# A change to a kernel

A Trainium2 kernel in Tile. Each change is traced through the code before it is run; then its result is given, and at the end why.

## The reference

~~~python
import numpy as np
def setup_inputs():
    N, E, D = 512, 65536, 1024
    return {
        "features": np.random.randn(N, D).astype(np.float32),
        "src": np.random.randint(0, N, size=(E,)).astype(np.int64),
        "dst": np.random.randint(0, N, size=(E,)).astype(np.int64),
        "w": np.random.randn(D, D).astype(np.float32),
    }
def reference(features, src, dst, w):
    N, D = features.shape
    src_feat = features[src]
    msg = src_feat @ w
    out = np.zeros((N, D), dtype=np.float32)
    np.add.at(out, dst, msg)
    return out.astype(np.float32)
import numpy as _np_drawn
_drawn = setup_inputs
def setup_inputs():
    _np_drawn.random.seed(125018694)
    return _drawn()
~~~

## The kernel

This version passes the check below.

~~~python
from contextlib import ExitStack
import concourse.bass as bass
import concourse.tile as tile
from concourse import bass_utils, mybir
from concourse._compat import with_exitstack
from concourse.masks import make_identity
F32 = mybir.dt.float32
F16 = mybir.dt.float16
BF16 = mybir.dt.bfloat16
F8 = mybir.dt.float8e5
F8E4 = mybir.dt.float8e4
I32 = mybir.dt.int32
I16 = mybir.dt.int16
Alu = mybir.AluOpType
Act = mybir.ActivationFunctionType
DR = mybir.MatmulPerfMode.DoubleRow
P = 128
N = 512
D = 1024
E = 65536
NT = E // P
NS = N // P
ND = D // P
LANES = 4
KR = 32
KU = 29
BK = 4
BT = LANES * BK
NB = NT // BT
NG = NT // LANES
WD, WS = 64, 32
NW = WS + WD
FAR = -(2.0 ** 32)
UNIT = 2.0 ** 14
CHUNKS = (32, 64, 96, 160, 160)
def count_in_full(ctx, tc, sb, ring, psum, raw, f_sb, w_sb, ident, out):
    nc = tc.nc
    ft_sb = sb.tile([P, ND, NS, P], F16, name="ft_sb")
    h_sb = sb.tile([P, NS, D], F16, name="h_sb")
    for i in range(NS):
        ps = psum.tile([P, ND, P], F16, name="ft_ps", tag="bank")
        for m in range(ND):
            nc.tensor.transpose(ps[:, m, :], f_sb[:, i, m * P : (m + 1) * P], ident[:])
        nc.vector.tensor_copy(ft_sb[:, :, i, :], ps[:])
        for h in range(2):
            ps = psum.tile([P, 512], F32, name="h_ps", tag="bank")
            for m in range(ND):
                nc.tensor.matmul(
                    ps[:], ft_sb[:, m, i, :], w_sb[:, m, h * 512 : (h + 1) * 512], start=(m == 0), stop=(m == ND - 1)
                )
            nc.vector.tensor_copy(h_sb[:, i, h * 512 : (h + 1) * 512], ps[:])
    keys = sb.tile([P, 2, NT], I16, name="keys")
    low = sb.tile([P, NT], I16, name="low")
    nc.vector.tensor_copy(keys[:, 1, :], raw[:, 0, :, 0])
    nc.vector.tensor_copy(low[:], raw[:, 1, :, 0])
    nc.vector.tensor_scalar(keys[:, 0, :], low[:], 384, None, op0=Alu.bitwise_and)
    nc.vector.tensor_scalar(low[:], low[:], 127, None, op0=Alu.bitwise_and)
    half = sb.tile([P, 2, NT], I16, name="half")
    nc.vector.tensor_scalar(half[:, 0, :], low[:], 1, None, op0=Alu.logical_shift_right)
    nc.vector.tensor_scalar(half[:, 1, :], low[:], 1, 6, op0=Alu.bitwise_and, op1=Alu.logical_shift_left)
    for a in range(2):
        nc.vector.tensor_tensor(keys[:, 0, :], keys[:, 0, :], half[:, a, :], op=Alu.add)
    W = 4
    wide = sb.tile([P, N], I16, name="wide")
    nc.gpsimd.iota(wide[:], pattern=[[1, N]], base=0, channel_multiplier=0)
    zero = sb.tile([P, N], BF16, name="zero")
    nc.vector.memset(zero[:], 0.0)
    full = [psum.tile([P, N], F32, name=f"full{i}", tag="bank") for i in range(NS)]
    for i in range(NS):
        nc.tensor.matmul(full[i][:], zero[:, 0:P], zero[:], start=True, stop=False, skip_group_check=True)
    key = sb.tile([P, 2, W], I16, name="key")
    hot = sb.tile([P, 2, W, N], BF16, name="hot")
    with tc.For_i(0, NT, W) as t:
        nc.vector.tensor_copy(key[:, 0, :], keys[:, 0, bass.ds(t, W)])
        nc.vector.tensor_copy(key[:, 1, :], keys[:, 1, bass.ds(t, W)])
        for a in range(2):
            nc.vector.tensor_tensor(
                hot[:, a],
                wide[:].unsqueeze(1).broadcast_to([P, W, N]),
                key[:, a].unsqueeze(2).broadcast_to([P, W, N]),
                op=Alu.is_equal,
            )
        for u in range(W):
            for i in range(NS):
                nc.tensor.matmul(
                    full[i][:], hot[:, 0, u, i * P : (i + 1) * P], hot[:, 1, u, :],
                    start=False, stop=False, skip_group_check=True,
                )
    whole = sb.tile([P, N], I32, name="whole")
    part = sb.tile([P, N], I32, name="part")
    c16 = sb.tile([P, 2, NS, N], F16, name="c16")
    for i in range(NS):
        nc.tensor.matmul(full[i][:], zero[:, 0:P], zero[:], start=False, stop=True, skip_group_check=True)
        nc.vector.tensor_copy(whole[:], full[i][:])
        nc.vector.tensor_scalar(part[:], whole[:], 255, None, op0=Alu.bitwise_and)
        nc.vector.tensor_copy(c16[:, 0, i, :], part[:])
        nc.vector.tensor_scalar(part[:], whole[:], 8, None, op0=Alu.logical_shift_right)
        nc.vector.tensor_copy(c16[:, 1, i, :], part[:])
    for b in range(NS):
        o_sb = ring.tile([P, D], F32, name="o_full", tag="o_sb")
        for h in range(2):
            ps = [psum.tile([P, 512], F32, name=f"part_ps{a}", tag="bank") for a in range(2)]
            for a in range(2):
                for i in range(NS):
                    nc.tensor.matmul(
                        ps[a][:], c16[:, a, i, b * P : (b + 1) * P], h_sb[:, i, h * 512 : (h + 1) * 512],
                        start=(i == 0), stop=(i == NS - 1),
                    )
            o = o_sb[:, h * 512 : (h + 1) * 512]
            nc.vector.tensor_copy(o, ps[0][:])
            nc.vector.scalar_tensor_tensor(o, ps[1][:], 256.0, o, op0=Alu.mult, op1=Alu.add)
        nc.sync.dma_start(out[b * P : (b + 1) * P, :], o_sb[:])
@with_exitstack
def kernel_body(
    ctx: ExitStack,
    tc: tile.TileContext,
    features: bass.AP,
    src: bass.AP,
    dst: bass.AP,
    w: bass.AP,
    out: bass.AP,
):
    nc = tc.nc
    sb = ctx.enter_context(tc.tile_pool(name="sb", bufs=1))
    ring = ctx.enter_context(tc.tile_pool(name="ring", bufs=4))
    acc = ctx.enter_context(tc.tile_pool(name="acc", bufs=1, space=bass.MemoryType.PSUM))
    psum = ctx.enter_context(tc.tile_pool(name="psum", bufs=7, space=bass.MemoryType.PSUM))
    def bank(name, dtype=F32, cols=512):
        return psum.tile([P, cols], dtype, name=name, tag="bank")
    order = ExitStack()
    order.enter_context(tc.manual_schedule())
    v = nc.vector
    raw = sb.tile([P, 2, NT, 4], I16, name="raw")
    src_v = src.rearrange("(p j) -> p j", p=P)
    dst_v = dst.rearrange("(p j) -> p j", p=P)
    for lo, hi in ((0, 32), (32, 128), (128, NT)):
        nc.sync.dma_start(raw[:, 0, lo:hi], dst_v[:, lo:hi].bitcast(I16))
        nc.sync.dma_start(raw[:, 1, lo:hi], src_v[:, lo:hi].bitcast(I16))
    f_sb = sb.tile([P, NS, D], F16, name="f_sb")
    w_sb = sb.tile([P, ND, D], F16, name="w_sb")
    def load_f(a):
        nc.gpsimd.dma_start(
            f_sb[64 * a : 64 * a + 64], features.rearrange("(i q a) d -> a q i d", i=NS, a=2)[a]
        )
    def load_w(h):
        nc.gpsimd.dma_start(
            w_sb[:, 4 * h : 4 * h + 4, :],
            w[512 * h : 512 * h + 512, :].rearrange("(m p) d -> p m d", p=P),
        )
    lane_row = sb.tile([P, 1], I16, name="lane_row")
    nc.gpsimd.iota(lane_row[:], pattern=[[0, 1]], base=0, channel_multiplier=1)
    ident = sb.tile([P, P], F16, name="ident")
    make_identity(nc, ident[:])
    ones = sb.tile([P, 1], F32, name="ones")
    nc.gpsimd.memset(ones[:], 1.0)
    feats = [sb.tile([P, max(CHUNKS) // BK, KR, BK], BF16, name=f"feat{a}") for a in range(2)]
    for a in range(2):
        nc.gpsimd.memset(feats[a][:, :, KU:KR, :], 0.0)
    blank = sb.tile([P, 512], BF16, name="blank")
    v.memset(blank[:], 0.0)
    junk = bank("junk")
    def warm(n):
        for _ in range(n):
            nc.tensor.matmul(junk[:], blank[:, 0:P], blank[:], start=True, stop=True)
    wkey = sb.tile([P, 3, 3], I16, name="wkey")
    codes = sb.tile([P, 3, KR], BF16, name="codes")
    code_t = sb.tile([P, 3, KR], BF16, name="code_t")
    v.memset(codes[:], 0.0)
    for j in range(2):
        v.tensor_scalar(
            wkey[:, :, j], lane_row[:].broadcast_to([P, 3]), 2 * j, 3,
            op0=Alu.logical_shift_right, op1=Alu.bitwise_and,
        )
    v.tensor_scalar(wkey[:, 0, 2:3], lane_row[:], 4, 1, op0=Alu.logical_shift_right, op1=Alu.bitwise_and)
    v.tensor_scalar(wkey[:, 1, 2:3], wkey[:, 0, 2:3], 2.0, None, op0=Alu.add)
    v.tensor_copy(wkey[:, 2, 2:3], wkey[:, 0, 2:3])
    def code(o, keys, k):
        v.tensor_scalar(o, keys, float(k), FAR, op0=Alu.not_equal, op1=Alu.mult)
    for k in range(4):
        code(codes[:, 0:2, k : k + 17 : 8], wkey[:, 0:2, :], k)
        code(codes[:, 2, 4 + k : 13 + k : 8], wkey[:, 2, 0:2], k)
        code(codes[:, 2, 20 + k : 21 + k], wkey[:, 2, 2:3], k % 2)
        v.memset(codes[:, 0:2, 24 + k : 25 + k], 60.0 * 256.0 ** k)
    v.memset(codes[:, 2, 28:29], 1.0)
    v.transpose(code_t[:].rearrange("p g w -> p (g w)"), codes[:].rearrange("p g r -> p (g r)"))
    warm(9)
    x16 = sb.tile([P, 2, NT], I16, name="x16")
    odd = sb.tile([P, NT], I16, name="odd")
    field = sb.tile([P, NT], I16, name="field")
    byte = sb.tile([P, NT], BF16, name="byte")
    todo = []
    ready = [0]
    credit = [0.0]
    def do():
        op, ns, z = todo.pop(0)
        op()
        credit[0] -= ns
        ready[0] = z or ready[0]
    def spend(ns):
        credit[0] += ns
        while todo and credit[0] >= todo[0][1]:
            do()
    def need(z):
        while ready[0] < z:
            do()
            credit[0] = max(credit[0], 0.0)
    def then(op, n, rate, z=None):
        todo.append((op, 70 + n * rate, z))
    def bits(o, x, sh, m, n):
        then(lambda: v.tensor_scalar(o, x, sh, m, op0=Alu.logical_shift_right, op1=Alu.bitwise_and), n, 0.26)
    def mac(o, a, s, b, n):
        then(lambda: v.scalar_tensor_tensor(o, a, s, b, op0=Alu.mult, op1=Alu.add), n, 1.04)
    dig = sb.tile([P, 4, 2, NT], I16, name="dig")
    rows = sb.tile([P, NG, P], BF16, name="rows")
    def prep(a, lo, n):
        c = slice(lo, lo + n)
        z = (lo + n) // BK
        feat = feats[a % 2][:, 0 : n // BK]
        def by4(x):
            return x.rearrange("p (g t) -> p g t", t=BK)
        def hot4(k):
            then(lambda: v.tensor_scalar(
                feat[:, :, k : k + 25 : 4, :].rearrange("p g j t -> p j g t"),
                dig[:].rearrange("p j a c -> p (j a) c")[:, 0:7, c].rearrange("p j (g t) -> p j g t", t=BK),
                float(k), None, op0=Alu.is_equal), 7 * n, 0.26)
        then(lambda: v.tensor_copy(x16[:, :, c], raw[:, :, c, 0]), 2 * n, 1.04)
        x, xd, xs = x16[:, :, c], x16[:, 0, c], x16[:, 1, c]
        bits(field[:, c], xs, 7, 3, n)
        bits(odd[:, c], xd, 0, 1, n)
        bits(dig[:, 0, :, c], x, 3, 3, 2 * n)
        mac(field[:, c], odd[:, c], 4.0, field[:, c], n)
        bits(dig[:, 1, :, c], x, 5, 3, 2 * n)
        then(lambda: v.tensor_scalar(byte[:, c], field[:, c], 12.0, 4.0, op0=Alu.mult, op1=Alu.add), n, 0.26)
        bits(dig[:, 2, 0, c], xd, 7, 3, n)
        bits(dig[:, 2, 1, c], xs, 0, 1, n)
        bits(dig[:, 3, :, c], x, 1, 3, 2 * n)
        for k in range(4):
            hot4(k)
        mac(feat.bitcast(I16)[:, :, 28, :], by4(dig[:, 3, 1, c]), 1024.0, by4(byte[:].bitcast(I16)[:, c]), n)
        def turn(g0, g1):
            then(lambda: v.transpose(
                rows[:, g0:g1, :].rearrange("p g e -> p (g e)").bitcast(I32),
                feat[:, g0 - lo // BK : g1 - lo // BK].rearrange("p g r t -> p (g r t)").bitcast(I32)
                .rearrange("p (g r t) -> p g t r", r=KR, t=2),
            ), 16 * 4 * (g1 - g0), 1.04, g1)
        for g0 in range(lo // BK, z, 8):
            turn(g0, min(g0 + 8, z))
    hot = [None] * NB
    def score(b):
        ps = [psum.tile([P, BK, NW], F32, name=f"score{l}", tag="bank", padded_shape=[P, BK, 128]) for l in range(LANES)]
        for k in range(BK):
            for l in range(LANES):
                r = slice(KR * l, KR * l + KU)
                nc.tensor.matmul(
                    ps[l][:, k, :], rows[r, b * BK + k, :], code_t[r].rearrange("r g w -> r (g w)"), start=True, stop=True
                )
        return ps
    def clip(b, ps):
        hot[b] = [ring.tile([P, BK, NW], I32, name=f"hot{l}", tag="hot", bufs=16) for l in range(LANES)]
        for l in range(LANES):
            if l in (() if b < 6 else (1, )):
                v.tensor_scalar(hot[b][l][:], ps[l][:], 0.0, None, op0=Alu.max)
            else:
                nc.scalar.activation(hot[b][l][:], ps[l][:], Act.Relu)
        spend((1400 if b < 6 else 800))
    cnt = acc.tile([P, 256], F32, name="cnt", tag="cnt", padded_shape=[P, 512])
    def count(b):
        for l in range(LANES):
            o8 = hot[b][l][:].rearrange("p k w -> p (k w)").bitcast(F8).rearrange("p (k c) -> p k c", k=BK)
            for k in range(0, BK, 2):
                nc.tensor.matmul(
                    cnt[:],
                    o8[:, k : k + 2, 4 * WD : 4 * NW],
                    o8[:, k : k + 2, 0 : 4 * WD],
                    start=(b == 0 and l == 0 and k == 0),
                    stop=(b == NB - 1 and l == LANES - 1 and k == BK - 2),
                    perf_mode=DR,
                )
    for a, n in enumerate(CHUNKS):
        prep(a, sum(CHUNKS[:a]), n)
    def before(b):
        return [c for c in range(NB) if min(c + 2, NB) == b]
    for b in range(NB + 1):
        for c in before(b):
            count(c)
        if b == NB:
            break
        need((b + 1) * BK)
        clip(b, score(b))
        warm((0 if b > 1 else 3 - 2 * b))
        if b == 14:
            go = sb.tile([1, 1], I16, name="go")
            nc.gpsimd.tensor_copy(go[:], x16[0:1, 0, ready[0] * BK - 1 : ready[0] * BK])
            load_f(0)
            load_f(1)
            load_w(0)
            load_w(1)
    v_i = sb.tile([P, 256], I32, name="v_i")
    v.tensor_scalar(v_i[:], cnt[:], UNIT, None, op0=Alu.mult)
    dig_i = sb.tile([P, 2, NS, 256], I32, name="dig_i")
    sums = sb.tile([P, 3], F32, name="sums")
    spare = sb.tile([P, NS * 256], BF16, name="spare")
    def digit(j, i):
        k = 3 * i + 12 * j
        if k == 21:
            v.tensor_scalar(dig_i[:, j, i, :], v_i[:], k, None, op0=Alu.logical_shift_right)
        else:
            v.tensor_scalar(dig_i[:, j, i, :], v_i[:], k, 7, op0=Alu.logical_shift_right, op1=Alu.bitwise_and)
    digit(0, 0)
    digit(0, 1)
    v.tensor_reduce(sums[:, 2:3], cnt[:], axis=mybir.AxisListType.X, op=Alu.max)
    for i in range(2, NS):
        digit(0, i)
    for i in range(NS):
        digit(1, i)
    v.tensor_scalar(sums[:, 2:3], sums[:, 2:3], 2.0**24 / UNIT, 2.0**20, op0=Alu.is_ge, op1=Alu.mult)
    for j in range(2):
        nc.scalar.activation(
            spare[:], dig_i[:, j].rearrange("p i c -> p (i c)"), Act.Copy, accum_out=sums[:, j : j + 1]
        )
    at_ps = [bank(f"at{m}") for m in range(ND - 1)]
    at_ps.append(acc.tile([P, 512], F32, name="at_last", tag="cnt"))
    at_sb = sb.tile([P, ND, 2, 256], F16, name="at_sb")
    for j in range(2):
        c = slice(256 * j, 256 * j + 256)
        for i in range(NS):
            for m in range(ND):
                nc.tensor.matmul(
                    at_ps[m][:, c], f_sb[:, i, m * P : (m + 1) * P], dig_i[:, j, i, :].bitcast(F8E4)[:, 0::4],
                    start=(i == 0), stop=(i == NS - 1),
                )
        for m in range(ND):
            if m % 2:
                v.tensor_scalar(at_sb[:, m, j, :], at_ps[m][:, c], 2.0**9, None, op0=Alu.mult)
            else:
                nc.scalar.activation(at_sb[:, m, j, :], at_ps[m][:, c], Act.Copy, scale=2.0**9)
    out_v = out.rearrange("(b p two) d -> two b p d", p=P, two=2)
    flag = sb.tile([1, 1], I32, name="flag")
    rs = sb.tile([P, 1], F32, name="rs")
    v.tensor_reduce(rs[:], sums[:], axis=mybir.AxisListType.X, op=Alu.add)
    for n, (j, b) in enumerate(((0, 0), (0, 1), (1, 0), (1, 1))):
        o_sb = ring.tile([P, D], F32, name="o_sb", tag="o_sb")
        for lo, hi in ((0, 512), (512, 1024)) if n < 3 else ((0, 512), (512, 768), (768, 1024)):
            ps = bank("o_ps", cols=hi - lo) if hi - lo == 512 else psum.tile(
                [P, hi - lo], F32, name="o_half", tag="bank", padded_shape=[P, 512])
            for m in range(ND):
                nc.tensor.matmul(
                    ps[:], at_sb[:, m, j, b * P : (b + 1) * P], w_sb[:, m, lo:hi], start=(m == 0), stop=(m == ND - 1)
                )
            if hi - lo == 512:
                (nc.scalar.copy if lo == 0 else v.tensor_copy)(o_sb[:, lo:hi], ps[:])
                nc.sync.dma_start(out_v[j, b, :, lo:hi], o_sb[:, lo:hi])
            else:
                mid = (lo + hi) // 2
                nc.scalar.copy(o_sb[:, lo:mid], ps[:, 0 : mid - lo])
                nc.scalar.dma_start(out_v[j, b, :, lo:mid], o_sb[:, lo:mid])
                v.tensor_copy(o_sb[:, mid:hi], ps[:, mid - lo :])
                nc.sync.dma_start(out_v[j, b, :, mid:hi], o_sb[:, mid:hi])
        if n == 0:
            tot_ps = psum.tile([1, 1], F32, name="tot_ps", tag="bank", padded_shape=[P, 512])
            nc.tensor.matmul(tot_ps[:], rs[:], ones[:], start=True, stop=True)
            v.tensor_scalar(flag[:], tot_ps[:], float(E), None, op0=Alu.not_equal)
    order.close()
    over = nc.values_load(flag[0:1, 0:1], min_val=0, max_val=1)
    with tc.If(over > 0):
        count_in_full(ctx, tc, sb, ring, psum, raw, f_sb, w_sb, ident, out)
_INS = ['features', 'src', 'dst', 'w']
_OUTS = [((512, 1024), 'float32')]
def kernel(**inputs):
    import numpy as _np
    import concourse.bacc as _bacc
    import concourse.tile as _tile
    from concourse import mybir as _mybir
    from concourse.bass_utils import run_bass_kernel_spmd as _run
    nc = _bacc.Bacc("TRN2", target_bir_lowering=False, num_devices=1)
    arrays, args = {}, []
    for name in _INS:
        a = _np.ascontiguousarray(inputs[name])
        if a.dtype.kind in "iu":
            a = a.astype(_np.int64)
        arrays[f"in_{name}_dram"] = a
        args.append(nc.dram_tensor(f"in_{name}_dram", a.shape, _mybir.dt.from_np(a.dtype), kind="ExternalInput").ap())
    for i, (shape, dtype) in enumerate(_OUTS):
        dt = _mybir.dt.from_np(_np.dtype(dtype))
        args.append(nc.dram_tensor(f"out_{i}_dram", shape, dt, kind="ExternalOutput").ap())
    with _tile.TileContext(nc) as tc:
        kernel_body(tc, *args)
    r = _run(nc, [arrays], core_ids=[0])
    got = tuple(r.results[0][f"out_{i}_dram"] for i in range(len(_OUTS)))
    return got[0]
~~~

## The check

Each version is built for the chip and then run in the instruction-level simulator with its race detector on. The run must end, and the outputs must be finite and agree with the reference within bounds. A version can fail by a data race, a semaphore race, a deadlock, NaN or inf, wrong values, a read of memory that it has not written, or a refusal by the build. The simulator fills memory that was never written with NaN and refuses most reads of bytes that still belong to an earlier tile. Tile gives a tile its slot at its first write; tiles of one tag take their slots in the order in which the code first writes them, while other ready work may be reordered; a deadlock over slots is found when the kernel is built.

## Change 1, to the kernel above

~~~diff
--- before.py
+++ after.py
@@ -33,8 +33,10 @@
 FAR = -(2.0 ** 32)
 UNIT = 2.0 ** 14
 CHUNKS = (32, 64, 96, 160, 160)
-def count_in_full(ctx, tc, sb, ring, psum, raw, f_sb, w_sb, ident, out):
+def count_in_full(ctx, tc, sb, ring, psum, raw, f_sb, w_sb, out):
     nc = tc.nc
+    ident = sb.tile([P, P], F16, name="ident")
+    make_identity(nc, ident[:])
     ft_sb = sb.tile([P, ND, NS, P], F16, name="ft_sb")
     h_sb = sb.tile([P, NS, D], F16, name="h_sb")
     for i in range(NS):
@@ -97,7 +99,7 @@
         nc.vector.tensor_scalar(part[:], whole[:], 8, None, op0=Alu.logical_shift_right)
         nc.vector.tensor_copy(c16[:, 1, i, :], part[:])
     for b in range(NS):
-        o_sb = ring.tile([P, D], F32, name="o_full", tag="o_sb")
+        o_sb = ring.tile([P, D], F32, name="o_full", tag="o_full", bufs=1)
         for h in range(2):
             ps = [psum.tile([P, 512], F32, name=f"part_ps{a}", tag="bank") for a in range(2)]
             for a in range(2):
@@ -135,7 +137,7 @@
     dst_v = dst.rearrange("(p j) -> p j", p=P)
     for lo, hi in ((0, 32), (32, 128), (128, NT)):
         nc.sync.dma_start(raw[:, 0, lo:hi], dst_v[:, lo:hi].bitcast(I16))
-        nc.sync.dma_start(raw[:, 1, lo:hi], src_v[:, lo:hi].bitcast(I16))
+        (nc.scalar if lo == 0 else nc.sync).dma_start(raw[:, 1, lo:hi], src_v[:, lo:hi].bitcast(I16))
     f_sb = sb.tile([P, NS, D], F16, name="f_sb")
     w_sb = sb.tile([P, ND, D], F16, name="w_sb")
     def load_f(a):
@@ -147,43 +149,38 @@
             w_sb[:, 4 * h : 4 * h + 4, :],
             w[512 * h : 512 * h + 512, :].rearrange("(m p) d -> p m d", p=P),
         )
-    lane_row = sb.tile([P, 1], I16, name="lane_row")
-    nc.gpsimd.iota(lane_row[:], pattern=[[0, 1]], base=0, channel_multiplier=1)
-    ident = sb.tile([P, P], F16, name="ident")
-    make_identity(nc, ident[:])
+    word = sb.tile([P, 3], I16, name="word")
+    for l in range(LANES):
+        nc.gpsimd.iota(word[KR * l : KR * l + KR, :], pattern=[[KR, 3]], base=0, channel_multiplier=1)
+    codes = sb.tile([P, 3, KR], BF16, name="codes")
+    nc.gpsimd.memset(codes[:], 0.0)
+    for k in range(4):
+        nc.gpsimd.memset(codes[:, 0:2, 24 + k : 25 + k], 60.0 * 256.0 ** k)
+    nc.gpsimd.memset(codes[:, 2, 28:29], 1.0)
     ones = sb.tile([P, 1], F32, name="ones")
     nc.gpsimd.memset(ones[:], 1.0)
     feats = [sb.tile([P, max(CHUNKS) // BK, KR, BK], BF16, name=f"feat{a}") for a in range(2)]
     for a in range(2):
         nc.gpsimd.memset(feats[a][:, :, KU:KR, :], 0.0)
-    blank = sb.tile([P, 512], BF16, name="blank")
+    blank = sb.tile([P, P], BF16, name="blank")
     v.memset(blank[:], 0.0)
     junk = bank("junk")
     def warm(n):
         for _ in range(n):
-            nc.tensor.matmul(junk[:], blank[:, 0:P], blank[:], start=True, stop=True)
+            nc.tensor.matmul(
+                junk[:], blank[:], blank[:].unsqueeze(1).broadcast_to([P, 4, P]), start=True, stop=True
+            )
     wkey = sb.tile([P, 3, 3], I16, name="wkey")
-    codes = sb.tile([P, 3, KR], BF16, name="codes")
     code_t = sb.tile([P, 3, KR], BF16, name="code_t")
-    v.memset(codes[:], 0.0)
-    for j in range(2):
+    for j in range(3):
         v.tensor_scalar(
-            wkey[:, :, j], lane_row[:].broadcast_to([P, 3]), 2 * j, 3,
-            op0=Alu.logical_shift_right, op1=Alu.bitwise_and,
+            wkey[:, :, j], word[:], 2 * j, 3, op0=Alu.logical_shift_right, op1=Alu.bitwise_and
         )
-    v.tensor_scalar(wkey[:, 0, 2:3], lane_row[:], 4, 1, op0=Alu.logical_shift_right, op1=Alu.bitwise_and)
-    v.tensor_scalar(wkey[:, 1, 2:3], wkey[:, 0, 2:3], 2.0, None, op0=Alu.add)
-    v.tensor_copy(wkey[:, 2, 2:3], wkey[:, 0, 2:3])
-    def code(o, keys, k):
-        v.tensor_scalar(o, keys, float(k), FAR, op0=Alu.not_equal, op1=Alu.mult)
     for k in range(4):
-        code(codes[:, 0:2, k : k + 17 : 8], wkey[:, 0:2, :], k)
-        code(codes[:, 2, 4 + k : 13 + k : 8], wkey[:, 2, 0:2], k)
-        code(codes[:, 2, 20 + k : 21 + k], wkey[:, 2, 2:3], k % 2)
-        v.memset(codes[:, 0:2, 24 + k : 25 + k], 60.0 * 256.0 ** k)
-    v.memset(codes[:, 2, 28:29], 1.0)
+        for o, g in ((codes[:, 0:2, k : k + 17 : 8], slice(0, 2)), (codes[:, 2, 4 + k : 21 + k : 8], 2)):
+            v.tensor_scalar(o, wkey[:, g], float(k), FAR, op0=Alu.not_equal, op1=Alu.mult)
     v.transpose(code_t[:].rearrange("p g w -> p (g w)"), codes[:].rearrange("p g r -> p (g r)"))
-    warm(9)
+    warm(8)
     x16 = sb.tile([P, 2, NT], I16, name="x16")
     odd = sb.tile([P, NT], I16, name="odd")
     field = sb.tile([P, NT], I16, name="field")
@@ -218,33 +215,38 @@
         feat = feats[a % 2][:, 0 : n // BK]
         def by4(x):
             return x.rearrange("p (g t) -> p g t", t=BK)
-        def hot4(k):
-            then(lambda: v.tensor_scalar(
-                feat[:, :, k : k + 25 : 4, :].rearrange("p g j t -> p j g t"),
-                dig[:].rearrange("p j a c -> p (j a) c")[:, 0:7, c].rearrange("p j (g t) -> p j g t", t=BK),
-                float(k), None, op0=Alu.is_equal), 7 * n, 0.26)
+        def hot4(k, on_act=False):
+            o = feat[:, :, k : k + 25 : 4, :].rearrange("p g j t -> p j g t")
+            d = dig[:].rearrange("p j a c -> p (j a) c")[:, 0:7, c].rearrange("p j (g t) -> p j g t", t=BK)
+            if on_act:
+                then(lambda: nc.scalar.activation(o, d, Act.Relu, scale=-1.0, bias=1.0), 0, 0.0)
+            else:
+                then(lambda: v.tensor_scalar(o, d, float(k), None, op0=Alu.is_equal), 7 * n, 0.26)
         then(lambda: v.tensor_copy(x16[:, :, c], raw[:, :, c, 0]), 2 * n, 1.04)
         x, xd, xs = x16[:, :, c], x16[:, 0, c], x16[:, 1, c]
-        bits(field[:, c], xs, 7, 3, n)
-        bits(odd[:, c], xd, 0, 1, n)
         bits(dig[:, 0, :, c], x, 3, 3, 2 * n)
-        mac(field[:, c], odd[:, c], 4.0, field[:, c], n)
         bits(dig[:, 1, :, c], x, 5, 3, 2 * n)
-        then(lambda: v.tensor_scalar(byte[:, c], field[:, c], 12.0, 4.0, op0=Alu.mult, op1=Alu.add), n, 0.26)
         bits(dig[:, 2, 0, c], xd, 7, 3, n)
         bits(dig[:, 2, 1, c], xs, 0, 1, n)
         bits(dig[:, 3, :, c], x, 1, 3, 2 * n)
-        for k in range(4):
-            hot4(k)
+        bits(field[:, c], xs, 7, 3, n)
+        bits(odd[:, c], xd, 0, 1, n)
+        hot4(0, on_act=a == 0)
+        mac(field[:, c], odd[:, c], 4.0, field[:, c], n)
+        hot4(1)
+        then(lambda: v.tensor_scalar(byte[:, c], field[:, c], 12.0, 4.0, op0=Alu.mult, op1=Alu.add), n, 0.26)
+        hot4(2)
         mac(feat.bitcast(I16)[:, :, 28, :], by4(dig[:, 3, 1, c]), 1024.0, by4(byte[:].bitcast(I16)[:, c]), n)
+        hot4(3)
         def turn(g0, g1):
             then(lambda: v.transpose(
                 rows[:, g0:g1, :].rearrange("p g e -> p (g e)").bitcast(I32),
                 feat[:, g0 - lo // BK : g1 - lo // BK].rearrange("p g r t -> p (g r t)").bitcast(I32)
                 .rearrange("p (g r t) -> p g t r", r=KR, t=2),
             ), 16 * 4 * (g1 - g0), 1.04, g1)
-        for g0 in range(lo // BK, z, 8):
-            turn(g0, min(g0 + 8, z))
+        step = 4 if a == 0 else 8
+        for g0 in range(lo // BK, z, step):
+            turn(g0, min(g0 + step, z))
     hot = [None] * NB
     def score(b):
         ps = [psum.tile([P, BK, NW], F32, name=f"score{l}", tag="bank", padded_shape=[P, BK, 128]) for l in range(LANES)]
@@ -258,7 +260,7 @@
     def clip(b, ps):
         hot[b] = [ring.tile([P, BK, NW], I32, name=f"hot{l}", tag="hot", bufs=16) for l in range(LANES)]
         for l in range(LANES):
-            if l in (() if b < 6 else (1, )):
+            if l in (() if b < 6 else (3, )):
                 v.tensor_scalar(hot[b][l][:], ps[l][:], 0.0, None, op0=Alu.max)
             else:
                 nc.scalar.activation(hot[b][l][:], ps[l][:], Act.Relu)
@@ -296,17 +298,18 @@
             load_w(0)
             load_w(1)
     v_i = sb.tile([P, 256], I32, name="v_i")
-    v.tensor_scalar(v_i[:], cnt[:], UNIT, None, op0=Alu.mult)
     dig_i = sb.tile([P, 2, NS, 256], I32, name="dig_i")
     sums = sb.tile([P, 3], F32, name="sums")
     spare = sb.tile([P, NS * 256], BF16, name="spare")
-    def digit(j, i):
+    def digit(j, i, c=slice(0, 256)):
         k = 3 * i + 12 * j
         if k == 21:
-            v.tensor_scalar(dig_i[:, j, i, :], v_i[:], k, None, op0=Alu.logical_shift_right)
+            v.tensor_scalar(dig_i[:, j, i, c], v_i[:, c], k, None, op0=Alu.logical_shift_right)
         else:
-            v.tensor_scalar(dig_i[:, j, i, :], v_i[:], k, 7, op0=Alu.logical_shift_right, op1=Alu.bitwise_and)
-    digit(0, 0)
+            v.tensor_scalar(dig_i[:, j, i, c], v_i[:, c], k, 7, op0=Alu.logical_shift_right, op1=Alu.bitwise_and)
+    for c in (slice(0, P), slice(P, 256)):
+        v.tensor_scalar(v_i[:, c], cnt[:, c], UNIT, None, op0=Alu.mult)
+        digit(0, 0, c)
     digit(0, 1)
     v.tensor_reduce(sums[:, 2:3], cnt[:], axis=mybir.AxisListType.X, op=Alu.max)
     for i in range(2, NS):
@@ -324,10 +327,14 @@
     for j in range(2):
         c = slice(256 * j, 256 * j + 256)
         for i in range(NS):
-            for m in range(ND):
-                nc.tensor.matmul(
-                    at_ps[m][:, c], f_sb[:, i, m * P : (m + 1) * P], dig_i[:, j, i, :].bitcast(F8E4)[:, 0::4],
-                    start=(i == 0), stop=(i == NS - 1),
+            parts = [(m, 0, 256) for m in range(ND)]
+            if i == j == 0:
+                parts = [(m, lo, lo + P) for lo in (0, P) for m in range(ND - 1)] + parts[-1:]
+            for m, lo, hi in parts:
+                nc.tensor.matmul(
+                    at_ps[m][:, 256 * j + lo : 256 * j + hi], f_sb[:, i, m * P : (m + 1) * P],
+                    dig_i[:, j, i, lo:hi].bitcast(F8E4)[:, 0::4],
+                    start=(i == j == lo == 0), stop=(i == NS - 1), skip_group_check=True,
                 )
         for m in range(ND):
             if m % 2:
@@ -339,23 +346,16 @@
     rs = sb.tile([P, 1], F32, name="rs")
     v.tensor_reduce(rs[:], sums[:], axis=mybir.AxisListType.X, op=Alu.add)
     for n, (j, b) in enumerate(((0, 0), (0, 1), (1, 0), (1, 1))):
-        o_sb = ring.tile([P, D], F32, name="o_sb", tag="o_sb")
-        for lo, hi in ((0, 512), (512, 1024)) if n < 3 else ((0, 512), (512, 768), (768, 1024)):
-            ps = bank("o_ps", cols=hi - lo) if hi - lo == 512 else psum.tile(
-                [P, hi - lo], F32, name="o_half", tag="bank", padded_shape=[P, 512])
+        for lo, hi in ((0, 512), (512, 1024)) if n < 3 else ((0, 512), (512, 768), (768, 896), (896, 1024)):
+            ps = psum.tile([P, hi - lo], F32, name="o_ps", tag="bank", padded_shape=[P, 512])
             for m in range(ND):
                 nc.tensor.matmul(
                     ps[:], at_sb[:, m, j, b * P : (b + 1) * P], w_sb[:, m, lo:hi], start=(m == 0), stop=(m == ND - 1)
                 )
-            if hi - lo == 512:
-                (nc.scalar.copy if lo == 0 else v.tensor_copy)(o_sb[:, lo:hi], ps[:])
-                nc.sync.dma_start(out_v[j, b, :, lo:hi], o_sb[:, lo:hi])
-            else:
-                mid = (lo + hi) // 2
-                nc.scalar.copy(o_sb[:, lo:mid], ps[:, 0 : mid - lo])
-                nc.scalar.dma_start(out_v[j, b, :, lo:mid], o_sb[:, lo:mid])
-                v.tensor_copy(o_sb[:, mid:hi], ps[:, mid - lo :])
-                nc.sync.dma_start(out_v[j, b, :, mid:hi], o_sb[:, mid:hi])
+            o_sb = ring.tile([P, hi - lo], F32, name="o_sb", tag="o_sb", bufs=6, padded_shape=[P, 512])
+            on_act = lo in (0, 768)
+            (nc.scalar.copy if on_act else v.tensor_copy)(o_sb[:], ps[:])
+            (nc.scalar if lo == 768 else nc.sync).dma_start(out_v[j, b, :, lo:hi], o_sb[:])
         if n == 0:
             tot_ps = psum.tile([1, 1], F32, name="tot_ps", tag="bank", padded_shape=[P, 512])
             nc.tensor.matmul(tot_ps[:], rs[:], ones[:], start=True, stop=True)
@@ -363,7 +363,7 @@
     order.close()
     over = nc.values_load(flag[0:1, 0:1], min_val=0, max_val=1)
     with tc.If(over > 0):
-        count_in_full(ctx, tc, sb, ring, psum, raw, f_sb, w_sb, ident, out)
+        count_in_full(ctx, tc, sb, ring, psum, raw, f_sb, w_sb, out)
 _INS = ['features', 'src', 'dst', 'w']
 _OUTS = [((512, 1024), 'float32')]
 def kernel(**inputs):
~~~

### Trace

1. The hunks, in order.
   - `count_in_full` loses its `ident` argument and builds `ident` from pool `sb` itself.
   - `o_full` gets its own tag with `bufs=1`.
   - The first `raw[:, 1, 0:32]` load moves to the scalar queue.
   - `lane_row` becomes `word` [P,3], filled by four 32-partition iotas; the `codes` memsets move to gpsimd.
   - `blank` shrinks to [P,128], and `warm` uses a broadcast moving operand.
   - `wkey` and `codes` are built with fewer instructions.
   - `prep` is reordered; `hot4(0)` of chunk 0 goes to ScalarE as a Relu; `turn` steps by 4 in chunk 0.
   - The vector clip moves from lane 1 to lane 3.
   - `v_i` and `digit(0,0)` are done in two halves.
   - The first `at_ps` pass is split by columns, with a new start flag.
   - The output pieces become separate `o_sb` tiles with `bufs=6`, and the tail is split 512/256/128/128.

2. `word`: `iota(word[KR*l : KR*l+KR, :], pattern=[[KR, 3]], channel_multiplier=1)`. With the channel counted from the start of the slice, row p of each lane holds p, 32+p, 64+p. Does that reproduce the old keys?
   - j=0: `&3` gives p&3 for all three groups, since 32 and 64 vanish.
   - j=1: `>>2 &3`; 32>>2=8 and 64>>2=16 vanish, leaving (p>>2)&3.
   - j=2: `>>4 &3`; group 0 gives p>>4, group 1 gives 2+(p>>4), group 2 gives (4+(p>>4))&3 = p>>4.
   
   The old code gave lane bit 4, that plus 2, and a copy of it. These are equal. If the channel were an absolute partition, lane 1 group 0 would give 2+(p>>4), which is wrong. The Trainium skill does not say how iota counts channels. The four-slice loop only makes sense with a relative count, so some risk remains here.

3. `codes`: for groups 0 and 1 the columns k, k+8, k+16 are unchanged. For group 2, `4 + k : 21 + k : 8` gives 4+k, 12+k, 20+k. The old column 20+k compared with `k % 2`; the new one compares with k. For k=2 and 3 the key is 0 or 1, so columns 22 and 23 become FAR everywhere. Does a feature ever light rows 22 or 23? Rows 20..23 are digit 5 of `(j a)`, which is `dig[:, 2, 1]` = xs&1. It never equals 2 or 3, so the feature is 0 there, and 0 times a finite FAR is 0. The score is unchanged.

4. Who writes `codes` before the transpose? Gpsimd zeroes all of it, then writes columns 24..27 of groups 0 and 1 and column 28 of group 2. VectorE then writes columns up to 23. All 96 columns are written. The overlapping gpsimd writes are a tracked write-after-write, so Tile keeps them in order. The gpsimd-to-vector overlap is a tracked dependency. `wkey[:, :, j]` for j=0..2 fills all nine keys.

5. `warm`: the stationary operand is `blank[:]` [128,128]; the moving operand is [128,4,128] with a zero step in the middle, 512 columns in all; the output is 512 fp32, one bank. Would the builder object to a 2-D output against a 3-D moving operand? The element counts agree and partitions come from dim 0 alone, which is what the hardware rule asks. The DoubleRow matmuls in `count` already pass a 3-D operand with a 2-D output, though in another mode. The builder's own shape test is not printed. The values are zeros and nothing reads `junk`.

6. `prep` order. `hot4(0)` reads `dig` digits 0..6, that is `dig[:,0..2,:]` and `dig[:,3,0]`. All five `bits` into `dig` now precede it. `field` and `odd` precede the first `mac`; that precedes `byte`; `byte` and `dig[:,3,1]` precede the row-28 `mac`. All of row set 0..28 is written before any `turn`, and rows 29..31 come from the gpsimd memset. No read moved ahead of its writer.

7. ScalarE form: Relu(1−d) with d in 0..3 gives 1, 0, 0, 0, equal to `is_equal 0`. The I16 input converts to fp32; the output is BF16 in SBUF; each pattern has three free dims (7, 8, 4). The bias 1.0 is a constant, and ScalarE takes an immediate or a pointer. `o` and `d` are locals of each `hot4` call, so the lambdas bind correctly. DVE's `turn` reads the rows ACT wrote, and Tile supplies that wait. ACT waits only for DVE digits issued earlier in program order, so no cycle forms.

8. `turn` with step 4: chunk 0 has z=8, giving (0,4) and (4,8), so `ready` becomes 4, then 8. Block 0 needs 4 and block 1 needs 8. Input is 4·2·32=256 words; output is 4·128 bf16, also 256 words. Later chunks keep 8.

9. `at_ps` start flags: `i == j == lo == 0` is true only for i=0, j=0, lo=0.
   - Trip i=0, j=0: m=0..6 with lo=0 start; then m=0..6 with lo=128 do not start; then m=7 with 0..256 starts.
   - By the PSUM page of the Trainium skill, a start clears the written-bits of the whole bank in the quadrants written, here all four. The lo=128 columns then have clear bits and overwrite.
   - Trips i=1..3 accumulate onto columns 0..255, whose bits are set.
   - j=1, i=0 has no start: columns 256..511 were cleared by the same earlier start and not written since, so they overwrite; i=1..3 add.
   
   Could an old bit survive from the bank's score tiles? The start covers the 2 KiB bank, so no. Only one start is issued per bank, so no group is disturbed.

10. `dig_i[:, j, i, lo:hi].bitcast(F8E4)[:, 0::4]` gives 512 bytes, 128 picked, matching the 128 output columns. `v_i` and `digit(0,0)` halves are both written before `digit(0,1)` reads all of `v_i`. Matmul lo=0 reads only the first half.

11. Slots: at0..at6 are first written in order m=0..6, filling the seven `bank` slots. `at_last` takes the `cnt` slot after `v_i` and the max reduce, which wait on no later PE work. Ten `o_ps` plus `tot_ps` then rotate as the `at_ps` evacuations, earlier in program order, release banks.

12. Output: ten `o_sb` tiles over six slots. Tile 7 waits for the store of tile 1, issued earlier on sync. For n=3, lo=0 and 768 go to ACT, 512 and 896 to DVE; the pieces cover 0..1024 without overlap. Each store reads exactly the tile just written.

13. Space: `o_sb` was 4·4 KiB; now it is 6·2 KiB plus 4 KiB for `o_full`, the same 16 KiB. `ident` is the same size and `blank` shrinks. In `count_in_full`, `ident` is written by `make_identity` before the first transpose, and `o_full` with one slot only serialises the four stores.

14. Weighing: no fault followed to a failure. The riskiest new access is the unstarted `at_ps` write to columns 128..255 and 256..511, closed by `start=(i == j == lo == 0)` clearing the whole bank first. What stays open is iota's channel base and the builder's view of the broadcast moving operand; both look meant and legal. The forecast is that the version should pass.

Verdict before the run: it passes the check (chance of passing: 84 in 100).

### Result

The version passed the check. It also gave the right result on a Trainium2 chip.

## Why change 1 passed

A near version gave wrong values:

~~~text
output 0 (512, 1024): relative error 2.484e-01 (under 2e-2 is asked for); farthest at (186, 167): -506.2712097167969 for -1511.9383544921875
~~~

From that version to this one:

~~~diff
--- before.py
+++ after.py
@@ -261,5 +261,5 @@
         hot[b] = [ring.tile([P, BK, NW], I32, name=f"hot{l}", tag="hot", bufs=16) for l in range(LANES)]
         for l in range(LANES):
-            if l in (() if b < 6 else (1, )):
+            if l in (() if b < 6 else (3, )):
                 v.tensor_scalar(hot[b][l][:], ps[l][:], 0.0, None, op0=Alu.max)
             else:
@@ -328,11 +328,13 @@
         c = slice(256 * j, 256 * j + 256)
         for i in range(NS):
-            for lo, hi in ((0, P), (P, 256)) if i == j == 0 else ((0, 256),):
-                for m in range(ND):
-                    nc.tensor.matmul(
-                        at_ps[m][:, 256 * j + lo : 256 * j + hi], f_sb[:, i, m * P : (m + 1) * P],
-                        dig_i[:, j, i, lo:hi].bitcast(F8E4)[:, 0::4],
-                        start=(i == 0), stop=(i == NS - 1), skip_group_check=(j == 0),
-                    )
+            parts = [(m, 0, 256) for m in range(ND)]
+            if i == j == 0:
+                parts = [(m, lo, lo + P) for lo in (0, P) for m in range(ND - 1)] + parts[-1:]
+            for m, lo, hi in parts:
+                nc.tensor.matmul(
+                    at_ps[m][:, 256 * j + lo : 256 * j + hi], f_sb[:, i, m * P : (m + 1) * P],
+                    dig_i[:, j, i, lo:hi].bitcast(F8E4)[:, 0::4],
+                    start=(i == j == lo == 0), stop=(i == NS - 1), skip_group_check=True,
+                )
         for m in range(ND):
             if m % 2:
~~~

The riskiest place is the split first pass into `at_ps`. For `i == j == 0` and `m` 0..6, columns 0..127 and 128..255 of one bank get separate matmuls. The PSUM page of the Trainium skill says a first matmul clears the written-bits of its whole 2 KiB bank in the quadrants it writes, not just its own columns; where a bit is clear, a later matmul overwrites.

`start=(i == j == lo == 0)` issues one start per bank. For `m` 0..6, columns 128..511 then find clear bits and overwrite on first contact, while 0..127 keep theirs, so `i` = 1..3 add.

The near version used `start=(i == 0)`, so the `lo` = 128 matmul started again and cleared the bits of 0..127. At `i` = 1 those columns were overwritten and their source-block-0 term vanished. Its `j` = 1 start came after the `j` = 0 sums were complete and cost nothing.

The message fits. Columns 0..127 of `j` = 0 feed `b` = 0 of `out_v[0]`, the even rows below 256, and row 186 is one. A quarter of the sum lost in a quarter of the rows gives about sqrt(1/16) = 0.25, against 2.484e-01.

The original kernel also wrote `start=(i == 0)`, but with one unsplit 256-column matmul per step, so no second start fell inside an open group.

The trace in hindsight. Step 9 decided it: it ran the first trip, the later `i` and `j` = 1 by hand and found one start per bank, which is what the near version lacks. One sentence is false, without effect: step 10's "Matmul lo=0 reads only the first half" holds for `m` 0..6, while the `m` = 7 matmul reads all 256 columns. The result settles step 5's doubt about the builder taking a broadcast moving operand with a 2-D output. Passing alone does not settle step 2's doubt about the iota channel count: with an absolute count lanes 1 and 3 would count nothing, `flag` would be set, and `count_in_full` would still write the right output. The near version settles it: it has the same iotas, and its wrong values show that `flag` was 0, so the count runs from each slice's start. The `count_in_full` part of step 13 was built; the near version's wrong values show that its branch was not taken there, and the lines that set `flag` do not differ.

To carry over. When a matmul that opens a PSUM accumulation group is split by columns within one bank, check that no later piece carries a start while the first piece's group is still open, because a start clears the written-bits of the whole bank in the quadrants it writes.
